# A change to a kernel

A Trainium2 kernel in raw Bass. Each change is traced through the code before it is run; then its result is given, and at the end why.

## The inputs

From the reference program:

~~~python
D_MODEL = 1024
BATCH = 1
SEQ = 128
DEPTH = 2
DEC_BATCH = 1
DEC_SEQ = 512
PAST_LEN = 128
GRID_W = 64
HEAD_DIM = 64
N_HEADS = D_MODEL // HEAD_DIM
H_RET = N_HEADS // 2
H_NA = N_HEADS - H_RET
RET_DK = HEAD_DIM
RET_DV = HEAD_DIM
RET_CHUNK = 128
WIN_R = 8
WIN_C = 16
NA_QB = 16
NA_KBW = NA_QB + WIN_C
NA_NCB = GRID_W // NA_QB
MLA_HEADS = N_HEADS
MLA_Q_LORA = 384
MLA_KV_LORA = 256
MLA_NOPE = 64
MLA_ROPE = 32
MLA_V = 64
MLA_SCALE = (MLA_NOPE + MLA_ROPE) ** -0.5
ROPE_BASE = 10000.0
D_FF = 4 * D_MODEL
Q_BLOCK = 128
N_A_LAYERS = (DEPTH + 1) // 2
N_C_LAYERS = DEPTH // 2
EPS = 1e-6
NEG_INF = -1e30
AC_IN = 2 * H_RET * RET_DK + 2 * H_RET * RET_DV + 3 * H_NA * HEAD_DIM
AC_OUT = H_RET * RET_DV + H_NA * HEAD_DIM
C_IN = MLA_Q_LORA + MLA_KV_LORA + MLA_ROPE
kernel_name = 'hybrid_retention_na_mla_flow_step'
~~~

The reference program's inputs, by name, type and shape:

~~~text
x_prompt: float32 [1, 128, 1024]
x_sample: float32 [1, 512, 1024]
state_ret_fwd: float32 [1, 1, 8, 64, 64]
state_ret_bwd: float32 [1, 1, 8, 64, 64]
cache_na_k: float32 [1, 1, 8, 128, 64]
cache_na_v: float32 [1, 1, 8, 128, 64]
cache_mla_ckv: float32 [1, 1, 128, 256]
cache_mla_kpe: float32 [1, 1, 128, 32]
c: float32 [1, 1024]
c_ctx: float32 [1024]
w_ada: float32 [2, 1024, 6144]
b_ada: float32 [2, 6144]
norm_gains: float32 [2, 4, 1024]
w_mlp_in: float32 [2, 1024, 4096]
w_mlp_out: float32 [2, 4096, 1024]
w_in_ac: float32 [1, 1024, 3584]
w_out_ac: float32 [1, 1024, 1024]
ret_decay_fwd: float32 [1, 8]
ret_decay_bwd: float32 [1, 8]
na_rpb: float32 [1, 8, 15, 31]
w_in_c: float32 [1, 1024, 672]
mla_q_norm: float32 [1, 384]
mla_kv_norm: float32 [1, 256]
w_uq: float32 [1, 384, 1536]
w_uk: float32 [1, 256, 1024]
w_uv: float32 [1, 256, 1024]
w_out_c: float32 [1, 1024, 1024]
~~~

## The kernel

This version passes the check below. Parts that the changes do not touch are left out, as marked.

~~~python
from contextlib import ExitStack
import concourse.bass as bass
from concourse import mybir
F32 = mybir.dt.float32
F32R = mybir.dt.float32r
ALU = mybir.AluOpType
ACT = mybir.ActivationFunctionType
AX = mybir.AxisListType
P = 128
D = 1024
KD = D // P
TL, TC = 512, 128
T = TL + TC
NP = 128
HALF = T // 2
ROWS, GRID_W = 8, 64
BLK = P // ROWS
NB = TL // P
# ... lines 19 to 22 left out
NKEY = KW * ROWS
RPB_R, RPB_C = 15, 31
KQ, KKV = 3, 2
ROPE = 32
DFF = 4096
CH = 8
NCH = DFF // (CH * P)
EPS = 1e-6
MLA_SCALE = 96 ** -0.5
LN2 = 0.6931471805599453
LOWEST = -3.0e38
STAGE = 4
PIECE = 1024
SHIFT1, SCALE1, GATE1, SHIFT2, SCALE2, GATE2 = range(6)
A1, G1, A2, G2 = range(4)
ROW_GAIN, ROW_C, ROW_CTX, ROW_QN, ROW_KVN, VROWS = 0, 64, 72, 80, 83, 85
# ... lines 39 to 57 stand in the diff
    out, at = {}, 0
    for row in table:
        out[row[0]] = at
        at += row[1]
# ... lines 62 to 66 left out
    for _, n, who in UNITS:
# ... lines 68 to 72 left out
def unit_tile(name, u):
    n = TILES[name]
    if KIND[name] in ("half0", "half1"):
# ... lines 76 to 94 stand in the diff
NORM_AT = first_of(NORMS)
NORM_NO = {name: n for n, (name, _) in enumerate(NORMS)}
NORM_K = dict(NORMS)
# ... lines 98 to 103 stand in the diff
PAIRS = NH // 2
N_NA = PAIRS * (NB + 1)
# ... lines 106 to 112 left out
ADA_RING = 3
# ... lines 114 to 117 left out
OPS = 2 * KD
IN_C = (3, 4, 5, 0, 1, 2)
GROUPS = tuple((0, j) for j in range(4, 12)) + tuple((1, j) for j in range(12))
G_AC, G_MLP0, G_ALL = 6, 18, 20
# ... lines 122 to 124 left out
BIAS_W = ROWS * RPB_C + 24
GATE_AT = (12, 14, 16, 18)
# ... lines 127 to 140 stand in the diff
            for step, later in (("sum", 1), ("copy", 2), ("turn", 3), ("columns", 5)):
                steps[step, *units[at + later]] = (n + count) // (2 * OPS) - 1
        n += count
# ... lines 144 to 146 left out
def build(nc, i, o):
    top = ExitStack()
    with top:
# ... lines 150 to 153 left out
        def lay(offset, *rows):
            with ExitStack() as s:
                if offset:
                    sb(f"pad{len(pads)}", [P, offset * 256], stack=s)
                    pads.append(offset)
                return [sb(name, shape, dt, s) for name, shape, dt in rows]
# ... lines 160 to 165 left out
        def pair(g, rows=slice(0, P)):
            b = first_bank(g)
            return ps[rows, b:b + 2, 0:HALF]
        def single(g, rows=slice(0, P)):
            return ps[rows, first_bank(g), 0:HALF]
        def half(s):
            return slice(HALF * s, HALF * (s + 1))
        def two(ap):
            return ap.rearrange("p (n c) -> p n c", n=2)
# ... lines 175 to 191 left out
        stage = sb("stage", [P, STAGE, PIECE])
        w_hi = sb("w_hi", [P, 2, PIECE], F32R)
        w_lo = sb("w_lo", [P, 2, PIECE], F32R)
# ... lines 195 to 201 left out
        oT, kn, nv, state, fin, kd, rvc, kT, gate, rv = lay(
# ... lines 203 to 219 left out
        [dback] = lay(127, ("dback", [P, 1024], F32))
        [nkt] = lay(134, ("nkt", [P, NH, HD], F32))
        s32 = [sq[:, 0, 0:384], sq[:, 1, 0:384], nt[:, 0, 0:384], nt[:, 1, 0:384]]
        hM_hi, hM_lo, r32, s2, h2_hi, h2_lo, yT = lay(
            0, ("hM_hi", [P, KD, T], F32R), ("hM_lo", [P, KD, T], F32R), ("r32", [P, 2, T], F32), ("s2", [P, 2, T], F32),
            ("h2_hi", [P, CH, T], F32R), ("h2_lo", [P, CH, T], F32R), ("yT", [P, KD, T], F32))
        qm, km, vm, ck_hi, ck_lo, rope, kmas, ckn = lay(
            0, ("qm", [P, NH_MLA, T], F32), ("km", [P, NH_MLA, T + NP], F32), ("vm", [P, 6, D], F32),
            ("ck_hi", [P, KKV, T + NP], F32R), ("ck_lo", [P, KKV, T + NP], F32R), ("rope", [P, T], F32),
            ("kmas", [P, T + NP], F32), ("ckn", [P, KKV, T + NP], F32))
# ... lines 230 to 237 stand in the diff
        peak_ctx, ident_r = w_lo[:, side[0], 752:864], w_lo[:, side[0], 896:1024]
        part_a = [nt[:, 1, 0:TL], rstd[:, 0:TL]]
# ... lines 240 to 246 stand in the diff
        decay_in, dist_in = sem("decay_in"), sem("dist_in")
        w_in = [sem(f"w_in{n}") for n in range(STAGE)]
# ... lines 249 to 251 left out
        w_hi_done, w_lo_done = sem("w_hi_done"), sem("w_lo_done")
        unit_done, act_evac, dve_evac = sem("unit_done"), sem("act_evac"), sem("dve_evac")
# ... lines 254 to 257 left out
        ada_acc, ada_red, row_out, row_t = [sem(n) for n in ("ada_acc", "ada_red", "row_out", "row_t")]
# ... lines 259 to 263 left out
        v_done, v_out = sem("v_done"), sem("v_out")
# ... lines 265 to 278 left out
        pc_t, pc_out, tok_t, tok_out, kmas_done, km_rope, qrope_done, vm_done, vm_out, km_zero = [
            sem(n) for n in ("pc_t", "pc_out", "tok_t", "tok_out", "kmas_done", "km_rope", "qrope_done", "vm_done",
                             "vm_out", "km_zero")]
# ... lines 282 to 292 left out
            def link(self, instruction):
                self.n += 1
                instruction.then_inc(self.sem, 1)
                self.engine.wait_ge(self.sem, self.at + self.n)
# ... lines 297 to 340 left out
        def piece_width(n):
            for name, k in PIECES:
                if PIECE_AT[name] <= n < PIECE_AT[name] + k:
                    if name == "in_c" and IN_C[piece_tile(name, n - PIECE_AT[name])] == 5:
# ... lines 345 to 383 stand in the diff
                .then_inc(ada_in[n % ADA_RING], 16)
        def slab_place(m):
            return (slab_ac if m < SLABS * G_AC else slab_mlp)[:, m % 2]
# ... lines 387 to 400 left out
        def _(sp):
            def load_piece(name, j):
                n = PIECE_AT[name] + j
                src = piece_source(name, j)
                if n >= STAGE:
                    sp.wait_ge(w_lo_done, n - STAGE + 1)
                dst = stage[:, n % STAGE, 0:piece_width(n)].rearrange("p (k m) -> p k m", k=src.shape[1])
                sp.dma_start(dst, src).then_inc(w_in[n % STAGE], 16)
# ... lines 409 to 411 left out
            def load_slab(m):
                layer, group = GROUPS[m // SLABS]
                if m >= 2:
                    sp.wait_ge(ada_acc, SLAB_K * 2 * (m - 1))
# ... lines 416 to 419 left out
            def load_mlp(layer):
                ops, _ = ADA[layer]
                for name, _ in mlp_stages(layer):
                    for j in range(dict(PIECES)[name]):
                        load_piece(name, j)
# ... lines 425 to 432 stand in the diff
                at = rpb[:, ROWS - 1:ROWS, 0:1]
                src = bass.AP(at.tensor, at.offset, [[RPB_R * RPB_C, NH], [-RPB_C, ROWS], [1, ROWS * RPB_C]])
# ... lines 435 to 519 left out
            for a, b in ((0, 4), (4, 7), (7, 8)):
                sp.wait_ge(y_out, b)
                cols = slice(P * a, P * b)
                sp.dma_start(o["y_sample"][0, :, cols].rearrange("(b p) d -> p b d", p=P), ytok[:, 0:NB, cols])\
                    .then_inc(stored, 16)
                sp.dma_start(o["y_prompt"][0, :, cols], ytok[:, NB, cols]).then_inc(stored, 16)
            sp.wait_ge(stored, 16 * 12)
        @block.tensor
        def _(pe):
            mm = nc.tensor.matmul
            def free_pair(g):
# ... lines 531 to 533 left out
                if g >= back:
                    a, d = EVAC[g - back]
                    if a:
                        pe.wait_ge(act_evac, a)
                    if d:
                        pe.wait_ge(dve_evac, d)
            def unit(name, u, k_tiles, m, x_hi, x_lo, ready=None, base=0, wide=None, beside=None):
                wide = wide or m
# ... lines 542 to 549 stand in the diff
                    if ready:
                        ready(k, j)
                    for s in range(2) if only is None else (only,):
                        out = ps[0:m, first_bank(g) + (s if only is None else 0), 0:HALF]
# ... lines 554 to 557 left out
                last.then_inc(unit_done, 1)
            def sum_squares(name, s):
                at, n, out = NORM_AT[name], NORM_K[name], sums_at(name, s)
                pe.wait_ge(sq_done[s], at + 1)
                if n > 2:
                    pe.wait_ge(added[s], ADD_AT[name] + n - 2)
                for b, tokens in enumerate(blocks(s)):
                    mm(out[:, b:b + 1], rstd[:, tokens], ones[:, 0:1], start=b == 0, stop=False)
                pe.wait_ge(sq_done[s], at + n)
                for b, tokens in enumerate(blocks(s)):
                    last = mm(out[:, b:b + 1], sq[:, (n - 1) % 2, tokens], ones[:, 0:1], start=False, stop=b == 2)
                last.then_inc(sums_done[s], 1)
            def spread_root(name, s):
                no, out = NORM_NO[name], spread(name, s)
                pe.wait_ge(rs_ready[s], no + 1)
                for b, (a, c) in enumerate(((0, 0), (P, 0), (2 * P, HALF - 2 * P))):
                    w = min(P, HALF - a)
                    last = mm(out[:, a:a + w], rs[:, no % 2, 3 * s + b:3 * s + b + 1].to_broadcast([P, P]),
                              ident[:, P - w:P], start=True, stop=True)
                last.then_inc(rstd_done[s], 1)
# ... lines 578 to 647 left out
            for j in range(20):
# ... lines 649 to 651 left out
                if j == 19:
                    pe.wait_ge(act_evac, EVAC[18][0])
# ... lines 654 to 656 left out
            for part in range(2):
                for j in range(4):
                    n = PIECE_AT["rv"] + 4 * part + j
                    pe.wait_ge(w_lo_done, n + 1)
                    for b in range(5):
                        if part and j == 0:
                            pe.wait_ge(v_out, b + 1)
# ... lines 664 to 670 stand in the diff
                            last = mm(out, xh, wh, start=False, stop=k == KD - 1)
                        if part == 0 and j == 1 and b == 0:
                            turn_rows(2, 1)
                    last.then_inc(v_done, 1)
# ... lines 675 to 813 left out
            for t in range(N_NA + 3):
# ... lines 815 to 817 left out
                    na_turn(t - 2)
                if t >= 3:
# ... lines 820 to 827 stand in the diff
                    pe.wait_ge(o_lo_done, KD + k + 1 if layer else j + 1)
                x_hi, x_lo = (o_hi, o_lo) if layer else (h2_hi, h2_lo)
                for u in range(16):
                    unit(name, u, KD, P, x_hi, x_lo, ready=ready if u == 0 else None,
                         beside=sums_beside(f"y{layer}a", f"in{layer}m", 0, 5, u - 8))
            def mlp(layer):
                y_name, x_name = f"y{layer}a", f"in{layer}m"
                base = 40 * layer
                for name, c in mlp_stages(layer):
                    s = unit_tile(name, 0)[1] if c == 0 else None
                    for u in range(16 if c == NCH - 1 and name[0] == "d" else 8):
                        at = u + 8 * (name[0] == "d")
# ... lines 840 to 842 left out
                        else:
                            def ready(k, j):
                                pe.wait_ge(h2_lo_done, base + k + 1)
                            after = sums_beside(y_name, x_name, 1, 9, at) if s == 0 else None
                            if c == NCH - 1 and layer == 0:
                                after = sums_beside("y0m", "in1", 0, 5, u - 8)
                            elif c == NCH - 1 and u == 8:
                                after = {4: lambda: sum_squares("y1m", 0)}
                            elif c == NCH - 1 and u == 9:
                                after = {0: lambda: spread_root("y1m", 0)}
# ... lines 853 to 876 left out
                j, s = unit_tile("in_c", u)
# ... lines 878 to 883 left out
            for h in range(NH_MLA):
# ... lines 885 to 890 left out
                if h == 6:
                    pe.wait_ge(cn_lo, 2 * KQ + KKV)
# ... lines 893 to 896 left out
            g0, n0 = UNIT_AT["uk"], PIECE_AT["uk"]
            for m in range(8):
                g, n = g0 + m, n0 + m // 4
                pe.wait_ge(w_lo_done, n + 1)
# ... lines 901 to 907 stand in the diff
                        mm(out, wl, xh, start=k == 0, stop=False)
                        mm(out, wh, xl, start=False, stop=False)
                        last = mm(out, wh, xh, start=False, stop=k == KKV - 1)
                last.then_inc(unit_done, 1)
            pe.wait_ge(act_evac, EVAC[UNIT_AT["uk"] + 7][0])
# ... lines 913 to 922 left out
            def rough_scores(p, e, b):
# ... lines 924 to 929 left out
                mm(ps[:, 1, 0:NP], q, k_hi[e][:, TL:T], start=True, stop=True).then_inc(a_s, 1)
            for j in range(12):
                s, b = j // 6, j % 6
                n = PIECE_AT["uv"] + s
                pe.wait_ge(w_lo_done, n + 1)
# ... lines 935 to 941 stand in the diff
                    mm(out, xl, wh, start=False, stop=False)
                    last = mm(out, xh, wh, start=False, stop=k == KKV - 1)
                last.then_inc(vm_done, 1)
# ... lines 945 to 1074 left out
        def _(act):
            chain = Chain(act, "act_chain")
            f = nc.scalar.activation
            def square(name, s, k, src):
# ... lines 1079 to 1084 left out
                f(dst, src, ACT.Square).then_inc(sq_done[s], 1)
            def square_root(name, s, features):
                no = NORM_NO[name]
                act.wait_ge(sums_done[s], no + 1)
                if no >= 2:
                    act.wait_ge(rstd_done[s], no - 1)
                f(rs[:, no % 2, 3 * s:3 * s + 3], sums_at(name, s), ACT.Sqrt, scale=1.0 / features, bias=eps[:])\
                    .then_inc(root_done[s], 1)
            def operand(name, s, k, out):
                act.wait_ge(h_full[s], KD * MOD_NO[name] + k + 1)
                f(out[:, k, half(s)], norm_place(name, s, k), ACT.Copy).then_inc(h_hi_done[s], 1)
            def y_square(name, stage, u):
                j, s = unit_tile(stage, u)
                act.wait_ge(dve_evac, EVAC[UNIT_AT[stage] + u][1])
                square(name, s, u % 8, yT[:, j, half(s)])
# ... lines 1100 to 1112 stand in the diff
                for n in split_after(UNIT_AT[name] + u):
                    act_split(act, n)
            def mod_rows(n):
# ... lines 1116 to 1118 left out
                f(modrow_a[:, n % 2, :], ps[0:2, n % 2, 0:ADA_W], ACT.Copy).then_inc(modrow_done, 1)
# ... lines 1120 to 1221 left out
            def na_copy(t, e):
# ... lines 1223 to 1226 left out
                f(pTA[:, 2 * (t % 2) + e, 0:w], ps[:, 4 + e, 0:w], ACT.Copy).then_inc(na_pt, 1)
            def head_pair_high(k):
# ... lines 1229 to 1232 left out
                f(h2_hi[:, k, :], oT[:, k, :], ACT.Copy).then_inc(o_hi_done, 1)
# ... lines 1234 to 1243 left out
            def up(name, u, v):
                g, (j, s) = UNIT_AT[name] + u, unit_tile(name, u)
                cols = slice(0, T) if s is None else half(s)
                act.wait_ge(unit_done, g + 1)
                if v >= 2:
                    act.wait_ge(h2_lo_done, v - 1)
                if s is None:
                    f(two(r32[:, v % 2, :]), pair(g), ACT.Relu).then_inc(act_evac, 1)
# ... lines 1252 to 1267 stand in the diff
                    row_copy(steps["copy", name, u], 6)
            def mlp(layer):
                y_name, x_name, v = f"y{layer}a", f"in{layer}m", 40 * layer
                for name, c in mlp_stages(layer):
                    early = c == 0 and unit_tile(name, 0)[1] == 0
                    for u in range(16 if c == NCH - 1 and name[0] == "d" else 8):
# ... lines 1274 to 1293 stand in the diff
            def past_copies():
                act.wait_ge(pc_t, 1)
                for k in range(KKV):
                    f(ckn[:, k, TL:TL + NP], ps[:, 6, P * k:P * (k + 1)], ACT.Copy)
                act.wait_ge(km_zero, 3)
                f(kmas[64:96, TL:TL + NP], ps[0:ROPE, 7, 0:P], ACT.Copy).then_inc(pc_out, 1)
            for u in range(12):
# ... lines 1301 to 1314 stand in the diff
                    square_root("cq", 0, KQ * P)
                if u in (9, 11):
                    s_ = u // 11
                    for k in range(KQ):
                        act.wait_ge(cn_full, KQ * s_ + k + 1)
                        f(cq_hi[:, k, half(s_)], nt[:, k % 2, half(s_)], ACT.Copy).then_inc(cn_hi, 1)
                if u == 9:
                    square_root("cq", 1, KQ * P)
                split("in_c", u)
# ... lines 1324 to 1329 stand in the diff
                elif u >= 10:
                    act.wait_ge(act_evac, EVAC[g][0])
# ... lines 1332 to 1337 left out
            act.wait_ge(act_evac, EVAC[UNIT_AT["in_c"] + 11][0])
            f(kmas[64:96, TL + NP:T + NP], cT[0:ROPE, 5, TL:T], ACT.Copy).then_inc(km_rope, 1)
            for h in range(NH_MLA):
                g = UNIT_AT["uq"] + h
                split("uq", h)
                act.wait_ge(unit_done, g + 1)
                if h == 0:
                    act.wait_ge(cn_lo, 2 * KQ)
                f(two(qm[96:P, h, :]), pair(g, slice(64, 96)), ACT.Copy, scale=MLA_SCALE).then_inc(q_plain, 1)
                f(two(qm[0:64, h, :]), pair(g, slice(0, 64)), ACT.Copy, scale=MLA_SCALE).then_inc(act_evac, 1)
                if h == 1:
                    act.wait_ge(pc_out, 1)
                    for k in range(KKV):
                        act.wait_ge(cn_full, 2 * KQ + k + 1)
                        f(ck_hi[:, k, :], ckn[:, k, :], ACT.Copy).then_inc(cn_hi, 1)
# ... lines 1353 to 1432 left out
            for p in range(MLA_PAIRS):
                for i in range(10):
# ... lines 1435 to 1443 left out
                    if p == MLA_PAIRS - 1 and i == 3:
                        act.wait_ge(r_t, NH_MLA)
                        for n in range(2):
                            act_split(act, PIECE_AT["out1"] + n)
# ... lines 1448 to 1454 stand in the diff
                src = ps[:, 2 * (k % 2):2 * (k % 2) + 2, :].rearrange("p n c -> p (n c)")[:, 0:T]
                f(ytok[:, :, P * k:P * (k + 1)], src.rearrange("p (b f) -> p b f", b=5), ACT.Copy).then_inc(y_out, 1)
        @block.vector
        def _(dve):
            chain = Chain(dve, "dve_chain")
            link = chain.link
            tt, ts, stt = nc.vector.tensor_tensor, nc.vector.tensor_scalar, nc.vector.scalar_tensor_tensor
            def root(name, s):
                no = NORM_NO[name]
                dve.wait_ge(root_done[s], no + 1)
                nc.vector.reciprocal(rs[:, no % 2, 3 * s:3 * s + 3], rs[:, no % 2, 3 * s:3 * s + 3])\
                    .then_inc(rs_ready[s], 1)
            def residual(name, layer, which, r, s, k):
                first, cols = KD * r, half(s)
# ... lines 1469 to 1477 left out
            def modulate(name, layer, which, shift, s, k):
                cols = half(s)
# ... lines 1480 to 1715 left out
            def na_rowmin(t, e):
# ... lines 1717 to 1721 left out
                add = bm[:, n % 2, e, :] if b < NB else bm[:, 0, 0, NKEY:NKEY + NP]
                if t >= 2:
                    dve.wait_ge(na_e, 2 * (t - 2) + e + 1)
                nc.vector.tensor_tensor_reduce(s32[2 * (t % 2) + e][:, 0:w], ps[:, 2 * (t % 2) + e, 0:w], add, -1.0,
                                               -LOWEST, ALU.add, ALU.min, smA[:, 0, x:x + 1]).then_inc(na_max, 1)
            def na_norm(t, e):
# ... lines 1728 to 1730 left out
                ts(pA[:, x, 0:w], pA[:, x, 0:w], smA[:, 2, x:x + 1], None, ALU.mult).then_inc(na_p, 1)
# ... lines 1732 to 1738 left out
            for m in range(PAIRS):
                dve.wait_ge(gn_mm, m + 1)
                b = 4 + 2 * (m % 2)
                tt(two(oT[:, m, :]), two(oT[:, m, :]), ps[:, b:b + 2, 0:HALF], ALU.mult).then_inc(gn_done, 1)
# ... lines 1743 to 1749 left out
                if t >= 4:
                    na_store(t - 4)
            def split(name, u):
                for n in split_after(UNIT_AT[name] + u):
                    dve_split(dve, n)
            def norm_beside(y, x, s, at, residuals, last, tiles):
                if at == 0:
                    root(y[0], s)
                if at == 1 and s:
                    dve.wait_ge(h_lo_done[0], KD * (MOD_NO[x[0]] + 1))
                for k in residuals.get(at, ()):
                    residual(*y, s, k)
                if at == last:
                    root(x[0], s)
                for k in tiles.get(at, ()):
                    modulate(*x, s, k)
            def project_out(layer):
                name = f"out{layer}"
                y, x = (f"y{layer}a", layer, G1, 2 * layer), (f"in{layer}m", layer, A2, SHIFT2)
# ... lines 1769 to 1775 stand in the diff
                v = 40 * layer
                ops, steps = ADA[layer]
                for name, c in mlp_stages(layer):
                    early = c == 0 and unit_tile(name, 0)[1] == 0
                    for u in range(16 if c == NCH - 1 and name[0] == "d" else 8):
                        if early and name[0] == "u" and u == 0:
                            for k in (6, 7):
# ... lines 1783 to 1820 stand in the diff
            def query_full(s, k):
                dve.wait_ge(rstd_done[s], NORM_NO["cq"] + 1)
# ... lines 1823 to 1831 left out
            for u in range(12):
                if u == 0:
                    for k in (6, 7):
                        modulate("in1", 1, A1, SHIFT1, 0, k)
                if u == 6:
# ... lines 1837 to 1843 stand in the diff
                    query_low(0, 0)
                    query_full(0, 2)
# ... lines 1846 to 2034 left out
            def norm_beside(x_name, s, at, residuals, tiles):
                for k in residuals.get(at, ()):
                    add_square(x_name, s, k)
                for k in tiles.get(at, ()):
                    low_part(x_name, s, k, hM_hi, hM_lo)
# ... lines 2040 to 2051 left out
            sweeps("y0m", "in1")
# ... lines 2053 to 2155 left out
    rope = np.concatenate([cos, sin, cos * MLA_SCALE, sin * MLA_SCALE]).astype(np.float32)
# ... lines 2157 to 2179 left out
~~~

## The check

Each version is built for the chip and then run in the instruction-level simulator with its race detector on. The run must end, and the outputs must be finite and agree with the reference within bounds. A version can fail by a data race, a semaphore race, a deadlock, NaN or inf, wrong values, a read of memory that it has not written, or a refusal by the build. The simulator fills memory that was never written with NaN and refuses most reads of bytes that still belong to an earlier tile. The race detector takes semaphore waits and drains, with what follows from them, as order. Queue order serves between TensorE's matmuls and transposes, except in the row-tile case below; on another engine it does not order a compute instruction's write after an earlier compute instruction's read, whatever the distance. It also counts as data races, when nothing orders them, two engines on one PSUM bank and 32-partition quadrant, reads included; two matmuls from different row tiles of one tiling mode into one bank and quadrant; and two Pool instructions in which different Q7 cores both read or both write the same 16 partitions, the cores being counted from each operand's start partition. A wait on an engine's compute instruction covers its earlier compute instructions. Most reads of SBUF or PSUM bytes last written under another tensor's name are refused, padding included.

## Change 1, to the kernel above

~~~diff
--- before.py
+++ after.py
@@ -39,19 +39,21 @@
 NORMS = (("in0", KD), ("y0a", KD), ("in0m", KD), ("y0m", KD), ("in1", KD), ("cq", KQ), ("ckv", KKV),
          ("y1a", KD), ("in1m", KD), ("y1m", KD))
 STAGES = (("ac", 20, "units", "a"), ("rv", 4, "values", ""), ("nv", 4, "values", ""), ("out0", 8, "sweeps", "a"),
-          ("up00", 8, "half0", "a"), ("down00", 8, "half0", "d"), ("up00b", 8, "half1", "a"),
-          ("down00b", 8, "half1", "d"), ("up01", 8, "units", "a"),
+          ("up00", 8, "half0", "a"), ("down00", 8, "half0", "a"), ("up00b", 8, "half1", "a"),
+          ("down00b", 8, "half1", "a"), ("up01", 8, "units", "a"),
           ("down01", 8, "units", "d"), ("up02", 8, "units", "a"), ("down02", 8, "units", "d"),
           ("up03", 8, "units", "a"), ("down03", 8, "sweeps", "d"),
           ("in_c", 6, "sweeps", "a"), ("uq", 8, "heads", "ad"), ("uk", 2, "keys", "a"), ("uv", 2, "values", ""),
           ("out1", 8, "sweeps", "a"),
-          ("up10", 8, "half0", "a"), ("down10", 8, "half0", "d"), ("up10b", 8, "half1", "a"),
-          ("down10b", 8, "half1", "d"), ("up11", 8, "units", "a"),
+          ("up10", 8, "half0", "a"), ("down10", 8, "half0", "a"), ("up10b", 8, "half1", "a"),
+          ("down10b", 8, "half1", "a"), ("up11", 8, "units", "a"),
           ("down11", 8, "units", "d"), ("up12", 8, "units", "a"), ("down12", 8, "units", "d"),
           ("up13", 8, "units", "a"), ("down13", 8, "sweeps", "d"))
 TILES = {name: n for name, n, _, _ in STAGES}
 KIND = {name: kind for name, _, kind, _ in STAGES}
-PIECES = tuple((name, 2 * n - 2 if kind == "sweeps" else n) for name, n, kind, _ in STAGES)
+KEEP = 5
+SECOND = {8: (3, 4, 5, 6, 7, 2, 1, 0), 6: (3, 4, 5, 2, 1, 0)}
+PIECES = tuple((name, 2 * n - KEEP if kind == "sweeps" else n) for name, n, kind, _ in STAGES)
 UNITS = tuple((name, {"units": n, "half0": n, "half1": n, "sweeps": 2 * n, "heads": 2 * n, "keys": 4 * n, "values": 0}[kind], who)
               for name, n, kind, who in STAGES)
 def first_of(table):
@@ -76,19 +78,50 @@
         return u, int(KIND[name][4])
     if KIND[name] != "sweeps":
         return u, None
-    if u < n:
-        return u, 0
-    return (n - 2 + u - n if u < n + 2 else 2 * n - 1 - u), 1
+    return (u, 0) if u < n else (SECOND[n][u - n], 1)
 def unit_piece(name, u):
     n = TILES[name]
     if KIND[name] == "heads":
         return u // 2
     if KIND[name] == "keys":
         return u // 4
-    return u if KIND[name] == "units" or u < n else u - 2
+    if u < n:
+        return u
+    tile = SECOND[n][u - n]
+    return tile if tile >= n - KEEP else u - KEEP
 def piece_tile(name, q):
     n = TILES[name]
-    return q if q < n else 2 * n - 3 - q
+    return q if q < n else SECOND[n][q + KEEP - n]
+def piece_used(n):
+    name = [x for x, k in PIECES if PIECE_AT[x] <= n][-1]
+    j = n - PIECE_AT[name]
+    if KIND[name] == "values":
+        return name, j
+    return "unit", max(UNIT_AT[name] + u for u in range(dict((x, k) for x, k, _ in UNITS)[name])
+                       if unit_piece(name, u) == j)
+def split_plan():
+    slots, before, after = [], [], []
+    free, last = {}, -1
+    for name, k in PIECES:
+        for j in range(k):
+            n = PIECE_AT[name] + j
+            wide = name in WIDE and (j >= 2 or name not in ENTRY)
+            allowed = range(2 + EXTRA * wide)
+            slot = min(allowed, key=lambda s: free.get(s, (-1, None)))
+            prior = free.get(slot, (-1, None))[1]
+            used, g = piece_used(n)
+            order = g if used == "unit" else UNIT_AT[name] - 1 + n / 1000
+            slots.append(slot)
+            before.append(prior)
+            at = -1
+            if prior is not None and piece_used(prior)[0] == "unit":
+                at = piece_used(prior)[1]
+            if name in ENTRY and j >= 2:
+                at = max(at, UNIT_AT[name] + (j - 1) // 2)
+            last = max(last, at)
+            after.append(last)
+            free[slot] = (order, n)
+    return slots, before, after
 def mlp_stages(layer):
     out = [(f"{part}{layer}0{late}", 0) for late in ("", "b") for part in ("up", "down")]
     return out + [(f"{part}{layer}{c}", c) for c in range(1, NCH) for part in ("up", "down")]
@@ -98,6 +131,11 @@
 ADD_AT = {name: sum(k - 2 for _, k in NORMS[:n]) for n, (name, _) in enumerate(NORMS)}
 PIECE_AT = first_of(PIECES)
 UNIT_AT = first_of(UNITS)
+EXTRA = 3
+WIDE = ("out0", "up00", "down00", "down03", "in_c", "uq", "out1", "up10", "down10", "down13")
+ENTRY = ("out0", "down03", "out1", "down13")
+SLOT, BEFORE, SPLIT_AFTER = split_plan()
+BY_HAND = tuple(range(PIECE_AT["out0"] + 2)) + (PIECE_AT["out1"], PIECE_AT["out1"] + 1)
 EVAC = evacuations()
 ADA = {}
 MOD_NO = {"in0": 0, "in0m": 1, "in1": 2, "in1m": 3}
@@ -127,14 +165,14 @@
 RES8, MOD8 = {1: (0, 1), 2: (2, 3), 3: (4, 5), 4: (6, 7)}, {6: (0, 1, 2), 7: (3, 4, 5)}
 RES6, MOD6 = {1: (0, 1, 2), 2: (3, 4, 5), 3: (6, 7)}, {5: (0, 1, 2)}
 RES16 = {n + 1: (n,) for n in range(KD)}
-MOD16 = {10: (0,), 11: (1, 2), 12: (3,), 13: (4, 5), 14: (6,), 15: (7,)}
+MOD16 = {11: (0,), 12: (1, 2), 13: (3, 4), 14: (5,), 15: (6, 7)}
 def ada_plan(layer):
     n, end = OPS * (G_AC if layer == 0 else G_MLP0), OPS * (G_MLP0 if layer == 0 else G_ALL)
     units = [(name, u) for name, c in mlp_stages(layer) for u in range(16 if c == NCH - 1 and name[0] == "d" else 8)]
-    rate = {f"up{layer}0": 0, f"down{layer}0": 0, f"up{layer}0b": 1, f"down{layer}0b": 2}
+    rate = {f"up{layer}0": 0, f"down{layer}0": 0, f"up{layer}0b": 0, f"down{layer}0b": 2}
     ops, steps = {}, {}
     for at, (name, u) in enumerate(units):
-        count = min(rate.get(name, 4 + (name[0] == "d")), end - n)
+        count = min(rate.get(name, 4 + 2 * (name[0] == "d")), end - n)
         if count:
             ops[name, u] = (n, count)
         if n // (2 * OPS) < (n + count) // (2 * OPS):
@@ -230,8 +268,9 @@
         [cT] = lay(40, ("cT", [P, 6, T], F32))
         pastc, tokc, rt = lay(60, ("pastc", [P, 288], F32), ("tokc", [P, 288], F32), ("rt", [P, 2, T], F32))
         cq_hi, cq_lo = lay(88, ("cq_hi", [P, KQ, T], F32R), ("cq_lo", [P, KQ, T], F32R))
+        wx_hi, wx_lo = lay(110, ("wx_hi", [P, EXTRA, PIECE], F32R), ("wx_lo", [P, EXTRA, PIECE], F32R))
         pT, qB = lay(112, ("pT", [P, P_RING, TL], F32), ("qB", [P, 2, 2, TL], F32))
-        side = [(PIECE_AT["uv"] + e) % 2 for e in range(2)]
+        side = [SLOT[PIECE_AT["uv"] + e] for e in range(2)]
         k_hi = [w_hi[:, side[e], 0:T] for e in range(2)]
         q_hi = [w_lo[:, side[e], 0:TL] for e in range(2)]
         peak = [w_lo[:, side[e], T:T + 104] for e in range(2)]
@@ -240,7 +279,7 @@
         part_b = [sq[:, 0, 0:TL], sq[:, 1, 0:TL]]
         inv = nt[:, 0, 0:TL]
         [o8] = lay(40, ("o8", [P, KD, 2 * (T + NP)], F32R))
-        [xN] = lay(110, ("xN", [P, KD, T], F32))
+        [xN] = lay(20, ("xN", [P, KD, T], F32))
         [ytok] = lay(0, ("ytok", [P, 5, D], F32))
         const_in, rows_in, x_in = sem("const_in"), sem("rows_in"), sem("x_in")
         ada_in = [sem(f"ada_in{n}") for n in range(ADA_RING)]
@@ -345,39 +384,34 @@
                         return KD * 64
                     return 768 if name == "uq" else PIECE
             return PIECE
-        def piece_used(n):
-            name = [x for x, k in PIECES if PIECE_AT[x] <= n][-1]
-            j = n - PIECE_AT[name]
-            if name in ("rv", "nv"):
-                return v_done, j + 1 + 4 * (name == "nv")
-            if name == "uv":
-                return vm_done, 6 * (j + 1)
-            if name == "uk":
-                return unit_done, UNIT_AT["uk"] + 4 * (j + 1)
-            if name == "uq":
-                return unit_done, UNIT_AT["uq"] + 2 * j + 2
-            if KIND[name] == "sweeps" and j >= TILES[name] - 2:
-                return unit_done, UNIT_AT[name] + j + 3
-            return unit_done, UNIT_AT[name] + j + 1
+        def piece_done(n):
+            name, j = piece_used(n)
+            if name == "unit":
+                return unit_done, j + 1
+            return (vm_done, 6 * (j + 1)) if name == "uv" else (v_done, j + 1 + 4 * (name == "nv"))
+        def hi_place(n):
+            return w_hi[:, SLOT[n], :] if SLOT[n] < 2 else wx_hi[:, SLOT[n] - 2, :]
+        def lo_place(n):
+            return w_lo[:, SLOT[n], :] if SLOT[n] < 2 else wx_lo[:, SLOT[n] - 2, :]
         def act_split(act, n):
             if n >= PIECE_AT["end"]:
                 return
             width = piece_width(n)
             act.wait_ge(w_in[n % STAGE], 16 * (n // STAGE + 1))
-            if n >= 2:
-                used, count = piece_used(n - 2)
+            if BEFORE[n] is not None:
+                used, count = piece_done(BEFORE[n])
                 act.wait_ge(used, count)
-            nc.scalar.activation(w_hi[:, n % 2, 0:width], stage[:, n % STAGE, 0:width], ACT.Copy)\
+            nc.scalar.activation(hi_place(n)[:, 0:width], stage[:, n % STAGE, 0:width], ACT.Copy)\
                 .then_inc(w_hi_done, 1)
         def dve_split(dve, n):
             if n >= PIECE_AT["end"]:
                 return
             width = piece_width(n)
             dve.wait_ge(w_hi_done, n + 1)
-            nc.vector.tensor_tensor(w_lo[:, n % 2, 0:width], stage[:, n % STAGE, 0:width],
-                                    w_hi[:, n % 2, 0:width].bitcast(F32), ALU.subtract).then_inc(w_lo_done, 1)
+            nc.vector.tensor_tensor(lo_place(n)[:, 0:width], stage[:, n % STAGE, 0:width],
+                                    hi_place(n)[:, 0:width].bitcast(F32), ALU.subtract).then_inc(w_lo_done, 1)
         def split_after(g):
-            return [n + 2 for n in range(PIECE_AT["end"] - 2) if piece_used(n) == (unit_done, g + 1)]
+            return [n for n in range(PIECE_AT["end"]) if SPLIT_AFTER[n] == g and n not in BY_HAND]
         def load_ada(queue, n):
             src = i["w_ada"][0].rearrange("(k p) m -> p k m", p=P)
             queue.dma_start(ada_a[:, n % ADA_RING], src[:, :, ADA_W * n:ADA_W * (n + 1)])\
@@ -425,8 +459,8 @@
                         n, count = ops.get((name, j), (0, 0)) if j < 8 else (0, 0)
                         for o in range(n, n + count):
                             if o % (2 * SLAB_K) == 0:
-                                if layer and o == OPS * G_MLP0:
-                                    sp.wait_ge(unit_done, UNIT_AT["up10"])
+                                if o == OPS * (G_MLP0 if layer else G_AC):
+                                    sp.wait_ge(unit_done, UNIT_AT[f"down{layer}0"] + 8)
                                 load_slab(o // (2 * SLAB_K))
             def table_rows():
                 rpb = i["na_rpb"][0]
@@ -542,8 +576,8 @@
                 g, n, (_, only) = UNIT_AT[name] + u, PIECE_AT[name] + unit_piece(name, u), unit_tile(name, u)
                 pe.wait_ge(w_lo_done, n + 1)
                 free_pair(g)
-                hi, lo = [w[:, n % 2, 0:k_tiles * wide].rearrange("p (k m) -> p k m", k=k_tiles)[:, :, base:base + m]
-                          for w in (w_hi, w_lo)]
+                hi, lo = [w[:, 0:k_tiles * wide].rearrange("p (k m) -> p k m", k=k_tiles)[:, :, base:base + m]
+                          for w in (hi_place(n), lo_place(n))]
                 for j, k in enumerate(range(k_tiles)):
                     if beside and j in beside:
                         beside[j]()
@@ -664,7 +698,7 @@
                         for kk in range(2):
                             k = 2 * j + kk
                             xh, xl = [x[:, k, P * b:P * (b + 1)] for x in (hA_hi, hA_lo)]
-                            wh, wl = [w[:, n % 2, 512 * kk:512 * (kk + 1)] for w in (w_hi, w_lo)]
+                            wh, wl = [w[:, 512 * kk:512 * (kk + 1)] for w in (hi_place(n), lo_place(n))]
                             out = ps[:, V_BANKS[b], :]
                             mm(out, xh, wl, start=k == 0, stop=False)
                             mm(out, xl, wh, start=False, stop=False)
@@ -820,8 +854,8 @@
                     na_values(t - 3)
             def sums_beside(y_name, x_name, s, last_sums, at):
                 return {0: {4: lambda: sum_squares(y_name, s)}, 1: {0: lambda: spread_root(y_name, s)},
-                        last_sums: {4: lambda: sum_squares(x_name, s)},
-                        last_sums + 1: {0: lambda: spread_root(x_name, s)}}.get(at)
+                        last_sums: {6: lambda: sum_squares(x_name, s)},
+                        last_sums + 1: {4: lambda: spread_root(x_name, s)}}.get(at)
             def project_out(layer):
                 name = f"out{layer}"
                 def ready(k, j):
@@ -901,7 +935,7 @@
                 free_pair(g)
                 for k in range(KKV):
                     c = 512 * k + P * (m % 4)
-                    wh, wl = [w[:, n % 2, c:c + P] for w in (w_hi, w_lo)]
+                    wh, wl = [w[:, c:c + P] for w in (hi_place(n), lo_place(n))]
                     for s in range(2):
                         out = ps[:, first_bank(g) + s, 0:384]
                         xh, xl = [x[:, k, 384 * s:384 * (s + 1)] for x in (ck_hi, ck_lo)]
@@ -935,7 +969,7 @@
                 if j >= 4:
                     pe.wait_ge(vm_out, j - 3)
                 for k in range(KKV):
-                    wh, wl = [w[:, n % 2, 512 * k:512 * (k + 1)] for w in (w_hi, w_lo)]
+                    wh, wl = [w[:, 512 * k:512 * (k + 1)] for w in (hi_place(n), lo_place(n))]
                     xh, xl = [x[:, k, P * b:P * (b + 1)] for x in (ck_hi, ck_lo)]
                     out = ps[:, 4 + j % 4, :]
                     mm(out, xh, wl, start=k == 0, stop=False)
@@ -1100,13 +1134,14 @@
             def x_square(name, s, r, k):
                 act.wait_ge(x_done[s], KD * r + k + 1)
                 square(name, s, k, xT[:, k, half(s)])
-            def norm_beside(y_name, x_name, s, r, at, residuals, last, operands):
+            def roots_beside(y_name, x_name, s, at, last):
                 if at == 0:
                     square_root(y_name, s, D)
+                if at == last:
+                    square_root(x_name, s, D)
+            def tiles_beside(x_name, s, r, at, residuals, operands):
                 for k in residuals.get(at, ()):
                     x_square(x_name, s, r, k)
-                if at == last:
-                    square_root(x_name, s, D)
                 for k in operands.get(at, ()):
                     operand(x_name, s, k, hM_hi)
             def split(name, u):
@@ -1252,16 +1287,19 @@
                 else:
                     f(r32[:, v % 2, cols], single(g), ACT.Relu).then_inc(act_evac, 1)
                 act.wait_ge(act_evac, EVAC[g][0])
+                if s == 0:
+                    f(s2[:, v % 2, cols], r32[:, v % 2, cols], ACT.Square)
                 f(h2_hi[:, j, cols], r32[:, v % 2, cols], ACT.Square).then_inc(h2_hi_done, 1)
             def project_out(layer):
                 name, y_name, x_name = f"out{layer}", f"y{layer}a", f"in{layer}m"
                 for u in range(16):
-                    norm_beside(y_name, x_name, 0, 2 * layer, u - 8, RES8, 5, MOD8)
+                    roots_beside(y_name, x_name, 0, u - 8, 6)
                     split(name, u)
                     g, (j, s) = UNIT_AT[name] + u, unit_tile(name, u)
                     act.wait_ge(unit_done, g + 1)
                     square(y_name, s, u % 8, single(g))
                     f(yT[:, j, half(s)], single(g), ACT.Copy).then_inc(act_evac, 1)
+                    tiles_beside(x_name, 0, 2 * layer, u - 8, RES8, MOD8)
             def ada_beside(layer, name, u):
                 _, steps = ADA[layer]
                 if ("copy", name, u) in steps:
@@ -1274,20 +1312,32 @@
                         if early and name[0] == "u" and u == 0:
                             for k in (6, 7):
                                 operand(x_name, 0, k, hM_hi)
+                        at = u + 8 * (name[0] == "d")
+                        final = c == NCH - 1 and name[0] == "d"
                         if early:
-                            norm_beside(y_name, x_name, 1, 2 * layer, u + 8 * (name[0] == "d"), RES16, 9, MOD16)
+                            roots_beside(y_name, x_name, 1, at, 10)
+                        if final and layer == 0:
+                            roots_beside("y0m", "in1", 0, u - 8, 6)
+                        elif final and u == 8:
+                            square_root("y1m", 0, D)
                         ada_beside(layer, name, u)
-                        if c == NCH - 1 and name[0] == "d":
-                            if u:
-                                y_square(f"y{layer}m", name, u - 1)
-                            if layer == 0:
-                                norm_beside("y0m", "in1", 0, 1, u - 8, RES8, 5, MOD8)
-                            elif u == 8:
-                                square_root("y1m", 0, D)
+                        if name == f"down{layer}3" and u == 0:
+                            act.wait_ge(ada_acc, OPS * (G_ALL if layer else G_MLP0))
+                            act.wait_ge(ada_red, (G_ALL if layer else G_MLP0) // 2)
                         split(name, u)
                         if name[0] == "u":
                             up(name, u, v)
                             v += 1
+                        elif c == 0:
+                            g, (j, s) = UNIT_AT[name] + u, unit_tile(name, u)
+                            act.wait_ge(unit_done, g + 1)
+                            f(yT[:, j, half(s)], single(g), ACT.Copy).then_inc(act_evac, 1)
+                        elif final:
+                            y_square(f"y{layer}m", name, u)
+                        if early:
+                            tiles_beside(x_name, 1, 2 * layer, at, RES16, MOD16)
+                        if final and layer == 0:
+                            tiles_beside("in1", 0, 1, u - 8, RES8, MOD8)
             head_pair_high(7)
             project_out(0)
             mlp(0)
@@ -1301,14 +1351,13 @@
                 g, (j, s) = UNIT_AT["in_c"] + u, unit_tile("in_c", u)
                 j = IN_C[j]
                 if u == 0:
-                    y_square("y0m", "down03", 15)
                     for k in (6, 7):
                         operand("in1", 0, k, hM_hi)
                 if u == 6:
                     for k in range(3, KD):
                         operand("in1", 1, k, hM_hi)
                 if u < 6:
-                    norm_beside("y0m", "in1", 1, 1, u, RES6, 4, MOD6)
+                    roots_beside("y0m", "in1", 1, u, 5)
                 if u == 6:
                     past_copies()
                 if u == 7:
@@ -1324,6 +1373,8 @@
                 act.wait_ge(unit_done, g + 1)
                 m = 64 if j == 5 else P
                 f(cT[0:m, j, half(s)], single(g, slice(0, m)), ACT.Copy).then_inc(act_evac, 1)
+                if u < 6:
+                    tiles_beside("in1", 1, 1, u, RES6, MOD6)
                 if j < KQ:
                     act.wait_ge(act_evac, EVAC[g][0])
                     square("cq", s, (u - 3) % 3, cT[:, j, half(s)])
@@ -1448,7 +1499,6 @@
             pair_high(MLA_PAIRS - 1)
             project_out(1)
             mlp(1)
-            y_square("y1m", "down13", 15)
             square_root("y1m", 1, D)
             for k in range(KD):
                 act.wait_ge(y_t, k + 1)
@@ -1769,7 +1819,7 @@
                 for u in range(16):
                     if u == 8:
                         dve.wait_ge(act_evac, EVAC[UNIT_AT[name] + 7][0])
-                    norm_beside(y, x, 0, u - 8, RES8, 5, MOD8)
+                    norm_beside(y, x, 0, u - 8, RES8, 6, MOD8)
                     split(name, u)
             def mlp(layer):
                 y, x = (f"y{layer}a", layer, G1, 2 * layer), (f"in{layer}m", layer, A2, SHIFT2)
@@ -1783,38 +1833,36 @@
                                 modulate(*x, 0, k)
                             dve.wait_ge(act_evac, EVAC[UNIT_AT[f"out{layer}"] + 15][0])
                         if early:
-                            norm_beside(y, x, 1, u + 8 * (name[0] == "d"), RES16, 9, MOD16)
+                            norm_beside(y, x, 1, u + 8 * (name[0] == "d"), RES16, 10, MOD16)
                         if (name, u) in ops:
                             ada_ops(*ops[name, u])
                         if ("columns", name, u) in steps:
                             mod_pair(steps["columns", name, u], 6)
+                        g, (j, s) = UNIT_AT[name] + u, unit_tile(name, u)
+                        cols = slice(0, T) if s is None else half(s)
+                        if name[0] == "d" and c:
+                            dve.wait_ge(unit_done, g + 1)
+                            if s is None:
+                                y_, p_ = two(yT[:, j, :]), pair(g)
+                            else:
+                                y_, p_ = yT[:, j, half(s)], single(g)
+                            tt(y_, y_, p_, ALU.add).then_inc(dve_evac, 1)
                         if c == NCH - 1 and layer == 0 and name[0] == "d":
-                            norm_beside(("y0m", 0, G2, 1), ("in1", 1, A1, SHIFT1), 0, u - 8, RES8, 5, MOD8)
+                            norm_beside(("y0m", 0, G2, 1), ("in1", 1, A1, SHIFT1), 0, u - 8, RES8, 6, MOD8)
                         elif c == NCH - 1 and name[0] == "d":
                             if u == 8:
                                 root("y1m", 0)
                             for k in RES8.get(u - 8, ()):
                                 last_tile(k, 0, xN_first)
                         split(name, u)
-                        g, (j, s) = UNIT_AT[name] + u, unit_tile(name, u)
-                        cols = slice(0, T) if s is None else half(s)
                         if name[0] == "u":
-                            dve.wait_ge(act_evac, EVAC[g][0])
-                            link(tt(s2[:, v % 2, cols], r32[:, v % 2, cols], r32[:, v % 2, cols], ALU.mult))
+                            if s != 0:
+                                dve.wait_ge(act_evac, EVAC[g][0])
+                                link(tt(s2[:, v % 2, cols], r32[:, v % 2, cols], r32[:, v % 2, cols], ALU.mult))
                             v += 1
                             dve.wait_ge(h2_hi_done, v)
                             tt(h2_lo[:, j, cols], s2[:, (v - 1) % 2, cols], h2_hi[:, j, cols].bitcast(F32), ALU.subtract)\
                                 .then_inc(h2_lo_done, 1)
-                            continue
-                        dve.wait_ge(unit_done, g + 1)
-                        if s is None:
-                            y_, p_ = two(yT[:, j, :]), pair(g)
-                        else:
-                            y_, p_ = yT[:, j, half(s)], single(g)
-                        if c == 0:
-                            nc.vector.tensor_copy(y_, p_).then_inc(dve_evac, 1)
-                        else:
-                            tt(y_, y_, p_, ALU.add).then_inc(dve_evac, 1)
             dve.wait_ge(stored, 16 * 4)
             project_out(0)
             mlp(0)
@@ -1837,7 +1885,7 @@
                     for k in range(3, KD):
                         modulate("in1", 1, A1, SHIFT1, 1, k)
                 if u < 6:
-                    norm_beside(("y0m", 0, G2, 1), ("in1", 1, A1, SHIFT1), 1, u, RES6, 4, MOD6)
+                    norm_beside(("y0m", 0, G2, 1), ("in1", 1, A1, SHIFT1), 1, u, RES6, 5, MOD6)
                 if u == 7:
                     root("cq", 0)
                 if u == 9:
~~~

### Trace

1. The hunks, in order.
- STAGES: down00, down00b, down10, down10b are evacuated by ACT only. KEEP = 5 and SECOND fix the second sweep; PIECES shrink to 2n-5.
- unit_tile, unit_piece, piece_tile follow SECOND. The module-level piece_used and split_plan are new.
- EXTRA, WIDE, ENTRY, SLOT, BEFORE, SPLIT_AFTER, BY_HAND are new.
- MOD16, rates and the 4 + 2 count in ada_plan change.
- wx_hi and wx_lo at offset 110; side from SLOT; xN from 110 to 20.
- act_split and dve_split use hi_place, lo_place, BEFORE; split_after uses SPLIT_AFTER and BY_HAND. The slab load waits on down{layer}0 + 8.
- PE: unit, rv, uk, uv read through the places; norm sums move within a unit.
- ACT: roots and tiles are separated, s2 is written for s == 0, yT is copied for c == 0, y_square loses its lag.
- DVE: the add comes before norm_beside, the c == 0 copy goes, and the s2 product is skipped for s == 0.

2. Sweep indices. For n = 8 there are 11 pieces. u = 8..12 take tiles 3..7 with pieces 3..7; u = 13, 14, 15 take tiles 2, 1, 0 with pieces 8, 9, 10. piece_tile(8) = SECOND[8][5] = 2. For n = 6 there are 7 pieces. u = 6..10 take tiles 3, 4, 5, 2, 1, all kept since tile >= 1; u = 11 takes tile 0, piece 6, and piece_tile(6) = SECOND[6][5] = 0. The maps agree.

3. Numbering. Pieces: out0 28..38, up00 39, down00 47, up00b 55, down03 111..121, in_c 122..128, uq 129..136, uk 137, uv 139. Units: out0 20, up00 36, down03 108..123, in_c 124..135, uq 136..151, uk 152..159.

4. Slots. Pieces 0..29 alternate 0, 1. out0 then takes 2, 3, 4, 0, 1, 2, 3, 4, 0, and up00/down00 rotate through five. Narrow stages alternate again until 112. down03: 113 to slot 2, 114 to 3, 115 to 4, 116 to 0, 117 to 1, 118 to 2, 119 to 3, 120 to 4, 121 to 0. in_c: 122 to 1 (unit 124), 123 to 2 (last unit 134), 124 to 3 (133), 125 to 4 (130), 126 to 0, 127 to 1 (132), 128 to 4 (135). Does a slot get refilled too early? act_split waits piece_done(BEFORE[n]), and BEFORE[128] = 125, used last at unit 130. The slot bookkeeping itself closes.

5. ACT/DVE handover of s2. For s == 0 ACT writes s2, then increments h2_hi_done on its next instruction; DVE waits h2_hi_done v before reading s2. A wait on an engine's compute instruction covers its earlier compute instructions. Reuse of s2 two trips later follows `act.wait_ge(h2_lo_done, v - 1)`. Closed.

6. yT in c == 0. ACT copies single(g) to yT and increments act_evac, matching "a". DVE's first add comes in down01 after unit_done of that unit; the PE's own earlier evacuation waits through free_pair carry ACT's copies. Closed as far as the printed lines go.

7. xN at 20 KiB. hM_hi fills 0..20 and hM_lo 20..40 (KD*T*4 = 20 KiB each). xN is 20 KiB, so 20..40; the last hM_lo read is by up13, and DVE has waited on down13 units before last_tile. ytok is 0..20. Disjoint and ordered.

8. Placement of wx. lay's pad is offset*256 fp32, that is offset KiB. wx_hi is 3*4 = 12 KiB: 110..122, slots 2, 3, 4 at 110, 114, 118. wx_lo is 122..134, slots 2, 3, 4 at 122, 126, 130. In the MLP layout yT is 40 + 5 + 5 + 40 = 90..110, so no overlap there. What of the MLA layout, which starts to fill during in_c? NH_MLA matches the 16 uq units. qm 16*2.5 = 40: 0..40. km 16*3 = 48: 40..88. vm 24: 88..112. ck_hi 6: 112..118. ck_lo: 118..124. rope 2.5: 124..126.5. kmas 3: 126.5..129.5. ckn 6: 129.5..135.5. Everything from ck_hi to kmas, and most of ckn, lies on wx_hi/wx_lo.

9. Are both live at once? past_copies runs at in_c u == 6 in ACT: `f(ckn[:, k, TL:TL + NP], ps[:, 6, ...])`. For k = 0 its bytes begin at 129.5 + 2 = 131.5 KiB and end at 132. Slot 4 of wx_lo is 130..134, so these are its elements 384..511, the k = 3 weight block. Slot 4 holds piece 125, in_c tile 3, which unit 130 (u = 6, SECOND[6][0] = 3) reads through lo_place.

10. What orders ACT's write with that read? ACT has waited for unit_done of unit 129 at u = 5, and then for `pc_t, 1`. Its wait for unit 130 comes later in the same trip. The PE waits for w_lo_done 126 and a freed bank pair; neither waits for the ckn copy, which has no increment until the kmas copy. The place of the pc_t turn is left out; unless it follows unit 130's reads, nothing holds the write off. The engines run independently, so this is a write against a PE read of the same bytes.

11. More on the same overlap. `kmas[64:96, TL:TL+NP]` is at 128.5..129, inside wx_lo slot 3 (126..130), where piece 124 waits for unit 133 (u = 9). In that trip ACT writes into this slot while piece 124 is still to be read, but past its 512 elements, which end at 128 KiB. The write is in trip 6, and the PE's read of piece 124 is three units on. The writes behind km_zero reach kmas too; their lines are left out.

12. uq. Piece 131 goes to slot 3 and 132 to slot 2 (prior 123, unit 134), used at units 140..143. At h == 1 ACT writes the whole of ck_hi, 112..118, which covers 112..113 of piece 132's 3 KiB at 110..113 and all of piece 131's high part at 114..117. Units 140..143 then read bytes that ck_hi owns. Even with favourable ordering in step 10, the weights are destroyed and the reads are of another tensor's bytes.

13. Remaining places. The side tiles use SLOT of uv, narrow, so 0 and 1. out1's extra slots begin in ACT's trip of unit 160, past pT and qB on the PE side. The slab wait and the ada_acc/ada_red waits before down03 separate slabs from the extra slots. No deadlock shows in these.

14. Weighing. The overlap of wx with ck_hi, kmas and ckn while in_c and uq use slots 2..4 is certain from the sums. It is met first in in_c, as unordered accesses by ACT and the PE to shared bytes; if the hidden pc_t turn ordered them, the refused read of foreign bytes would follow. The forecast is a data race, with a read of another tensor's bytes as the second possibility.

Verdict before the run: it fails with a data race (chance of passing: 8 in 100).

### Result

The version deadlocked.

~~~text
DeadlockException: Deadlock detected!
simulate(): machine quiescent with 56 timeline(s) still parked — deadlock:
  core 0 I-13658: parked on SemWait { wait: SyncWait { sync_type: semaphore, id: 120, ant_name: Some("unit_done"), wait_mode: sem_ge_imm, wait_value: Some(123), wait_reg: None }, receive_overhead_ns: 8 }
  core 0 I-17354: parked on SemWait { wait: SyncWait { sync_type: semaphore, id: 120, ant_name: Some("unit_done"), wait_mode: sem_ge_imm, wait_value: Some(123), wait_reg: None }, receive_overhead_ns: 7 }
  core 0 I-19091: parked on SemWait { wait: SyncWait { sync_type: semaphore, id: 156, ant_name: Some("h_hi_done0"), wait_mode: sem_ge_imm, wait_value: Some(17), wait_reg: None }, receive_overhead_ns: 35 }
[cut]
~~~

## Trying a fix

The cut message parks two waits on unit_done 123, the end of unit 122 (down03, u = 14); h_hi_done0 17 is in1's first operand, issued later in that trip. Inside unit 122, `spread_root("in1", 0)` needs rs_ready. DVE's root stands in norm_beside at u - 8 == 6, but the change put the add, which waits for unit 122, before it: a cycle. The root must precede that add; with last = 5 it follows unit 121's add, and ACT's square root needs nothing later. project_out and the early stages have no add ahead of it. Behind this, the overlap of steps 8 to 12 remains: in_c and uq cannot use wx. Two slots cannot hold five kept in_c tiles, so in_c keeps two, in the earlier order.

~~~diff
--- before.py
+++ after.py
@@ -52,7 +52,7 @@
 TILES = {name: n for name, n, _, _ in STAGES}
 KIND = {name: kind for name, _, kind, _ in STAGES}
-KEEP = 5
-SECOND = {8: (3, 4, 5, 6, 7, 2, 1, 0), 6: (3, 4, 5, 2, 1, 0)}
-PIECES = tuple((name, 2 * n - KEEP if kind == "sweeps" else n) for name, n, kind, _ in STAGES)
+KEEP = {8: 5, 6: 2}
+SECOND = {8: (3, 4, 5, 6, 7, 2, 1, 0), 6: (4, 5, 3, 2, 1, 0)}
+PIECES = tuple((name, 2 * n - KEEP[n] if kind == "sweeps" else n) for name, n, kind, _ in STAGES)
 UNITS = tuple((name, {"units": n, "half0": n, "half1": n, "sweeps": 2 * n, "heads": 2 * n, "keys": 4 * n, "values": 0}[kind], who)
               for name, n, kind, who in STAGES)
@@ -89,8 +89,8 @@
         return u
     tile = SECOND[n][u - n]
-    return tile if tile >= n - KEEP else u - KEEP
+    return tile if tile >= n - KEEP[n] else u - KEEP[n]
 def piece_tile(name, q):
     n = TILES[name]
-    return q if q < n else SECOND[n][q + KEEP - n]
+    return q if q < n else SECOND[n][q + KEEP[n] - n]
 def piece_used(n):
     name = [x for x, k in PIECES if PIECE_AT[x] <= n][-1]
@@ -133,5 +133,5 @@
 UNIT_AT = first_of(UNITS)
 EXTRA = 3
-WIDE = ("out0", "up00", "down00", "down03", "in_c", "uq", "out1", "up10", "down10", "down13")
+WIDE = ("out0", "up00", "down00", "down03", "out1", "up10", "down10", "down13")
 ENTRY = ("out0", "down03", "out1", "down13")
 SLOT, BEFORE, SPLIT_AFTER = split_plan()
@@ -1849,5 +1849,5 @@
                             tt(y_, y_, p_, ALU.add).then_inc(dve_evac, 1)
                         if c == NCH - 1 and layer == 0 and name[0] == "d":
-                            norm_beside(("y0m", 0, G2, 1), ("in1", 1, A1, SHIFT1), 0, u - 8, RES8, 6, MOD8)
+                            norm_beside(("y0m", 0, G2, 1), ("in1", 1, A1, SHIFT1), 0, u - 8, RES8, 5, MOD8)
                         elif c == NCH - 1 and name[0] == "d":
                             if u == 8:
~~~

DVE takes the in1 root after unit 121's add, ACT supplies its square root before any wait for unit 122, and the PE can finish that unit. in_c has ten pieces on slots 0 and 1, and wx is last read before past_copies by unit 122. The space total is unchanged. The remaining risk is left-out writers of rope or kmas, likely near down03, and the entry into out1, whose extra slots replace attention buffers. Chance of passing: 62 in 100.

The patched version passed the check.

The run confirms the patched version in the simulator; it was not run on a chip. The earlier root cures the cycle, and the add keeps its new place. The smaller `WIDE` gives up the extra slots of `in_c` and `uq`, and `in_c` keeps two tiles, not five. "cannot use wx" holds only for this layout, and no run tested those hunks alone. What the forecast says of writers of `rope` and `kmas` is a guess at left-out lines.

## Why change 1 failed

The rule is from the code: a wait cannot be met when what it waits for needs an increment queued behind it on the same engine. Before the change, `norm_beside` stood ahead of DVE's unit wait and issued the root a trip earlier, so nothing closed the cycle. A chip would hang too; the Trainium skill's "Debugging Trainium Hangs" lists unsatisfiable semaphore waits as a cause.

The trace in hindsight. Step 13 calls its list the "Remaining places", and it was wrong to stop there: its "No deadlock shows in these" covers only the places it names, and the order of the add, the root and unit 122 is not among them. Step 1 had noted for DVE that "the add comes before norm_beside" and for PE that norm sums move within a unit, yet no later step followed either. It also left out that DVE's `last` goes from 5 to 6, which puts the root behind the add of unit 122; the patch takes back that index alone for the root. Running `down03` u = 14 by hand would have shown it.

Steps 8 to 12 describe a separate fault, which would be met later, in `in_c` and `uq`. Their byte sums recount correctly: the past columns of `ckn` for k = 0, from 131.5 KiB, and those of `kmas` at 128.5 KiB lie in `wx_lo`, and the whole of `ck_hi`, 112 to 118 KiB, lies in `wx_hi`. No run shows it, as the failing version stopped first. Step 14 was right that the bytes overlap, but its forecast of a data race was false, and step 10 had left the order open.

To carry over. When a wait is moved ahead of other work on an engine, or work is moved behind a wait, check whether what the wait counts needs, directly or through another engine, something that the engine now issues afterwards. Here the unit waited for it between its own matmuls.
